# A change to a kernel

A Trainium2 kernel in Tile. Each change is traced through the code before it is run; then its result is given, and at the end why.

## The inputs

From the reference program:

~~~python
D_MODEL = 1024
BATCH = 1
SEQ = 256
DEPTH = 2
GRID_W = 64
CTX_LEN = 256
HEAD_DIM = 128
FNET_GROUPS = 4
FNET_GROUP_DIM = 64
FNET_WIDTH = FNET_GROUPS * FNET_GROUP_DIM
GQA_Q_HEADS = 6
GQA_KV_HEADS = 2
GQA_GROUP = GQA_Q_HEADS // GQA_KV_HEADS
AB_IN_WIDTH = FNET_WIDTH + (GQA_Q_HEADS + 2 * GQA_KV_HEADS) * HEAD_DIM
AB_OUT_WIDTH = FNET_WIDTH + GQA_Q_HEADS * HEAD_DIM
ROPE_THETA = 10000.0
Q_BLOCK = 128
NA_HEADS = 8
NA_WIDTH = NA_HEADS * HEAD_DIM
NA_KH = 8
NA_KW = 16
NA_ROWS_PER_BLOCK = Q_BLOCK // GRID_W
NEG_INF = -1e30
N_EXPERTS = 64
TOP_K = 8
EXPERT_DIM = 256
SHARED_DIM = 256
ROUTE_SCALE = 2.5
MOE_BLOCK = 128
DN_ALPHA = (2 * DEPTH) ** 0.25
DN_BETA = (8 * DEPTH) ** -0.25
N_EVEN = (DEPTH + 1) // 2
N_ODD = DEPTH // 2
LN_EPS = 1e-6
RMS_EPS = 1e-6
kernel_name = "hybrid_fourier_gqa_natten_moe_deepnorm"
_drawn_inputs = setup_inputs
def setup_inputs(seed: int = 0) -> dict:
    key = jax.random.key(seed)
    ks = iter(jax.random.split(key, 32))
    D = D_MODEL
    def nrm(shape, scale):
        return jax.random.normal(next(ks), shape, jnp.float32) * scale
    return {
        "x": nrm((BATCH, SEQ, D), 1.0),
        "c": nrm((BATCH, D), 1.0),
        "ctx": nrm((BATCH, CTX_LEN, D), 1.0),
        "c_ctx": nrm((D,), 1.0),
        "w_mod": nrm((DEPTH, D, 6 * D), 0.5 * D ** -0.5),
        "b_mod": nrm((DEPTH, 6 * D), 0.02),
        "ln1_g": 1.0 + nrm((DEPTH, D), 0.05),
        "ln1_b": nrm((DEPTH, D), 0.02),
        "ln2_g": 1.0 + nrm((DEPTH, D), 0.05),
        "ln2_b": nrm((DEPTH, D), 0.02),
        "ab_w_in": nrm((N_EVEN, D, AB_IN_WIDTH), D ** -0.5),
        "ab_w_fnet": nrm((N_EVEN, FNET_GROUPS, FNET_GROUP_DIM, FNET_GROUP_DIM), FNET_GROUP_DIM ** -0.5),
        "ab_q_norm": 1.0 + nrm((N_EVEN, HEAD_DIM), 0.05),
        "ab_k_norm": 1.0 + nrm((N_EVEN, HEAD_DIM), 0.05),
        "ab_w_out": nrm((N_EVEN, AB_OUT_WIDTH, D), AB_OUT_WIDTH ** -0.5 * DN_BETA),
        "na_w_in": nrm((N_ODD, D, 3 * NA_WIDTH), D ** -0.5),
        "na_rpb": nrm((N_ODD, NA_HEADS, 2 * NA_KH - 1, 2 * NA_KW - 1), 0.5),
        "na_w_out": nrm((N_ODD, NA_WIDTH, D), NA_WIDTH ** -0.5 * DN_BETA),
        "moe_w_router": nrm((DEPTH, D, N_EXPERTS), D ** -0.5),
        "moe_bias": nrm((DEPTH, N_EXPERTS), 0.01),
        "moe_w_gate": nrm((DEPTH, N_EXPERTS, D, EXPERT_DIM), D ** -0.5),
        "moe_w_up": nrm((DEPTH, N_EXPERTS, D, EXPERT_DIM), D ** -0.5),
        "moe_w_down": nrm((DEPTH, N_EXPERTS, EXPERT_DIM, D), EXPERT_DIM ** -0.5 * DN_BETA),
        "sh_w_gate": nrm((DEPTH, D, SHARED_DIM), D ** -0.5),
        "sh_w_up": nrm((DEPTH, D, SHARED_DIM), D ** -0.5),
        "sh_w_down": nrm((DEPTH, SHARED_DIM, D), SHARED_DIM ** -0.5 * DN_BETA),
    }
def setup_inputs(seed=0):
    import zlib
    import numpy as np
    out = dict(_drawn_inputs(seed))
    spreads = {}
    factors = {'ctx': 3.64, 'ab_q_norm': 8.0, 'ab_k_norm': 8.0, 'na_rpb': 8.0}
    for name, (base, spread) in spreads.items():
        noise = np.random.default_rng([zlib.crc32(name.encode()), seed]).standard_normal(out[name].shape)
        drawn = base * np.exp(spread * noise) if base else spread * noise
        out[name] = __import__('jax').numpy.asarray(drawn.astype(out[name].dtype))
    for name, factor in factors.items():
        out[name] = (out[name] * factor).astype(out[name].dtype)
    return out
~~~

## The kernel

This version passes the check below. Parts that the changes do not touch are left out, as marked.

~~~python
import math
from contextlib import ExitStack, nullcontext
from itertools import chain
import numpy as np
import concourse.bass as bass
import concourse.tile as tile
from concourse import mybir
from concourse.bass import ds
from concourse._compat import with_exitstack
F32 = mybir.dt.float32
F32R = mybir.dt.float32r
BF = mybir.dt.bfloat16
I32 = mybir.dt.int32
AF = mybir.ActivationFunctionType
OP = mybir.AluOpType
# ... lines 16 to 18 left out
D = 1024
# ... lines 20 to 22 left out
NJ = 8
# ... lines 24 to 95 left out
def tile_block(ctx: ExitStack, tc: tile.TileContext, I, out):
    nc = tc.nc
    V, A, G, T, S = nc.vector, nc.scalar, nc.gpsimd, nc.tensor, nc.sync
    const = ctx.enter_context(tc.tile_pool(name="const", bufs=1))
    wp = ctx.enter_context(tc.tile_pool(name="wp", bufs=1))
    keep = ctx.enter_context(tc.tile_pool(name="keep", bufs=1))
    pp = ctx.enter_context(tc.tile_pool(name="pp", bufs=8, space=PSUM))
    dp = ctx.enter_context(tc.tile_pool(name="dp", bufs=1, space=DRAM))
    def bank(dt=F32):
        return pp.tile([128, 512], dt, name="bank", tag="bank")
# ... lines 106 to 113 left out
    def k4(shape, name="k4", dt=F32):
        return keep.tile(shape, dt, name=name, tag="k4", bufs=NK4)
    def k2(shape, name="k2", dt=F32):
        return keep.tile(shape, dt, name=name, tag="k2", bufs=5)
    def t8(shape, name="t8", dt=F32R):
        return keep.tile(shape, dt, name=name, tag="t8", bufs=4)
# ... lines 120 to 129 left out
    class Stream:
        def __init__(self, ahead):
            self.items, self.n_load, self.n_work, self.ahead = [], 0, 0, ahead
        def add(self, load, work):
# ... lines 134 to 160 left out
    acc = {}
# ... lines 162 to 168 left out
    G.iota(it, pattern=[[1, 512]], base=-int(FAR), channel_multiplier=0, allow_small_or_imprecise_dtypes=True)
    ib = const.tile([128, 160], BF, name="ib")
    G.iota(ib, pattern=[[1, 160]], base=1, channel_multiplier=0, allow_small_or_imprecise_dtypes=True)
    pid = const.tile([128, 1], F32, name="pid")
    G.iota(pid, pattern=[[1, 1]], base=0, channel_multiplier=1, allow_small_or_imprecise_dtypes=True)
    dif = k2([128, 128], "dif")
    G.iota(dif, pattern=[[1, 128]], base=0, channel_multiplier=-1, allow_small_or_imprecise_dtypes=True)
    ub = const.tile([128, 128], BF, name="ub")
    V.tensor_scalar(ub, dif, 0.0, None, op0=OP.is_gt)
# ... lines 178 to 205 left out
    for l in range(2):
        raw.append(const.tile([128, 7, 2, NJ], F32, name=f"raw{l}"))
        par.append(const.tile([128, 8 + 2 * l, NJ], F32, name=f"par{l}"))
# ... lines 209 to 212 left out
    def busy(n):
        p = bank()
        for _ in range(n):
            T.matmul(p[:, :128], onesf, onesf, start=True, stop=True)
# ... lines 217 to 232 left out
    def mod_columns(l, s, p, wait=False):
        def copy():
            m = k2([128, 512], "mods")
            A.copy(m, p)
            pend_mod.append(lambda: V.reduce_sum(raw[l][:, s // 2, :, (s % 2) * 4:(s % 2) * 4 + 4], group_rows(m), axis=AX.X))
# ... lines 238 to 279 left out
    def mod_stream(st, l, slices, done, alloc=w8, wait=False):
        stt = {}
        def item(s, h):
            def load():
                w = alloc([128, 4, 512])
                S.dma_start(w, mwt[l, :, 4 * h:4 * h + 4, s * 512:s * 512 + 512])
                return w
# ... lines 287 to 294 left out
        def last(w):
# ... lines 296 to 346 left out
    def rsqrt(y, v, t):
        V.tensor_scalar(t.bitcast(I32), v.bitcast(I32), 1, None, op0=OP.arith_shift_right)
        V.tensor_scalar(y.bitcast(I32), t.bitcast(I32), -1.0, float(0x5f3759df - 2 ** 31), op0=OP.mult, op1=OP.add)
        V.tensor_scalar(v, v, 0.5, None, op0=OP.mult)
        for _ in range(3):
            V.tensor_mul(t, y, y)
            V.tensor_mul(t, t, v)
            V.scalar_tensor_tensor(y, t, 1.5, y, op0=OP.subtract, op1=OP.mult)
    class Stats:
        def __init__(self, pool, n, bufs=1):
            self.mv = pool.tile([128, n, 2], F32, name="mv", tag=f"mv{n}", bufs=bufs)
            self.rs = pool.tile([128, 3, n], F32, name="rs", tag=f"rs{n}", bufs=bufs)
            self.pool, self.n = pool, n
        def of(self, xs, root=False):
            for t, x in enumerate(xs):
                st = self.pool.tile([128, 2, 6], F32, name="st", tag="st", bufs=2)
                for k in range(2):
                    V.bn_stats(st[:, k], x[:, k * 512:k * 512 + 512])
                V.bn_aggr(self.mv[:, t], st.rearrange("p a b -> p (a b)"))
            y, v, t = [self.rs[:, k] for k in range(3)]
            V.tensor_scalar(v, self.mv[:, :, 1], EPS, None, op0=OP.add)
            if root:
                A.activation(t, self.mv[:, :, 1], AF.Sqrt, bias=epst)
                V.reciprocal(y, t)
                V.tensor_mul(t, y, y)
                V.scalar_tensor_tensor(t, t, -0.5, v, op0=OP.mult, op1=OP.mult)
                self.last = V.scalar_tensor_tensor(y, t, 1.5, y, op0=OP.add, op1=OP.mult)
            else:
                rsqrt(y, v, t)
            return self
        def __getitem__(self, t):
            return self.mv[:, t, 0:1], self.rs[:, 0, t:t + 1]
    def softmax(p, nk, mixp, scale, bias=None):
# ... lines 380 to 384 left out
        V.tensor_scalar(mx[:, 1:2], mx[:, 0:1], -scale, None, op0=OP.mult)
        A.activation(ps[:, :nk], p[:, :nk], AF.Exp, bias=mx[:, 1:2], scale=scale, accum_out=mx[:, 2:3])
        V.reciprocal(mx[:, 3:4], mx[:, 2:3])
        V.tensor_scalar(ps[:, :nk], ps[:, :nk], mx[:, 3:4], None, op0=OP.mult)
        return ps
    def transpose_P(ps, nk, PT, q0):
# ... lines 391 to 394 left out
        order["PT"] = A.copy(PT[:, :n, q0:q0 + 128], p[:, :nk].rearrange("p (n q) -> p n q", q=128))
    order = {}
    def behind():
        return tc.issue_after(order["PT"].ins) if "PT" in order else nullcontext()
    def w_parts(shape, src, eng=V):
        wh, wl = k4(shape, "wh", F32R), k4(shape, "wl", F32R)
        order["parts"] = split(wh, wl, src, eng)
        return wh, wl
    ready_parts = {}
    def prefetch(w, jj, eng=V):
        if (id(w), jj) not in ready_parts:
            ready_parts[id(w), jj] = w_parts([128, 2, 512], two(w, jj), eng)
    def project(w, out_mm, tick, n=4, eng=V, nxt=None, within=None):
        ps = [bank() for _ in range(n)]
        for jj in range(0, NJ, 2):
            prefetch(w, jj, eng)
            wh, wl = ready_parts.pop((id(w), jj))
            if nxt:
                if jj + 2 < NJ:
                    prefetch(w, jj + 2, eng)
                elif nxt() is not None:
                    prefetch(nxt(), 0, eng)
# ... lines 417 to 424 left out
        def f(p, i, j, wh, wl):
            sl = slice(i * 128, i * 128 + 128)
            mm3(p, h(0, j, sl), h(1, j, sl), wh, wl, j == 0, j == NJ - 1)
        return f
    def channel_major(h, n):
        def f(p, i, j, wh, wl):
            c = slice(i * 128, i * 128 + 128)
            xh, xl = h(0, j, slice(0, n)), h(1, j, slice(0, n))
            mm3(p[:, :n], wh[:, c], wl[:, c], xh, xl, j == 0, j == NJ - 1)
# ... lines 434 to 438 left out
    def w_out_split(store, n, q, w):
        if q == 0:
            store[n] = [halves("wo", F32R) for _ in range(2)]
        hi, lo = [two(o, 2 * q) for o in store[n]]
        split(hi, lo, w, G)
    def mixer_ab(mp, st):
# ... lines 445 to 450 left out
        xt.extend(load_x(t) for t in range(4))
# ... lines 452 to 456 left out
        def mod_quarter(k):
            p = bank()
            for h_, w in enumerate(wm.pop(k)):
                if k == 0:
                    busy((10, 5)[h_])
                mod_mm(p, w.rearrange("p j s n -> p j (s n)"), range(4 * h_, 4 * h_ + 4))
            m = k2([128, 512], "mods")
            with tc.issue_after(order["parts"][0].ins) if k else nullcontext():
                A.copy(m, p)
            def later():
                q = group_rows(m)
                for a in range(2):
                    order["quarter"] = V.reduce_sum(raw[0][:, a, :, 2 * k:2 * k + 2], q[:, :, 2 * a:2 * a + 2], axis=AX.X)
                mod_affine(0, slice(2 * k, 2 * k + 2))
            pend_mod.append(later)
        mod_quarter(0)
        prefetch(ws[2], 0)
        busy(3)
# ... lines 475 to 479 left out
        busy(6)
        gn = mp.tile([128, 2, 128], F32, name="gn")
        for q, nm in enumerate(("ab_q_norm", "ab_k_norm")):
            ap = I[nm][0]
            G.dma_start(gn[:, q], bass.AP(tensor=ap.tensor, offset=ap.offset, ap=[[0, 128], [1, 128]]))
        cs = k2([128, 2, 2, 128], "cs")
        with tc.issue_after(order["quarter"].ins):
            V.memset(cs[:, 0, 0, 0:1], 0.0)
        G.dma_start(cs, I["rope"].rearrange("(t p) k d -> p t k d", p=128))
        cg = k4([128, 2, 2, 2, 128], "cg")
        gsw = gn.rearrange("p q (h a i) -> p q h a i", h=2, a=2)
        for t in range(2):
            G.tensor_mul(cg[:, t, 0], gn, cs[:, t, 0:1].to_broadcast([128, 2, 128]))
            for q in range(2):
                d = cg[:, t, 1, q].rearrange("p (h a i) -> p h a i", h=2, a=2)
                c_ = cs[:, t, 1].rearrange("p (h a i) -> p h a i", h=2, a=2)
                for a in range(2):
                    G.tensor_mul(d[:, :, a], gsw[:, q, :, 1 - a], c_[:, :, a])
# ... lines 498 to 500 left out
        qkT = [k4([128, 2, 512], "qkT") for _ in range(4)]
        vf = [k4([128, 4, 256], "vf") for _ in range(2)]
        def heads(x, s, q, h0):
            n = 2
            x = x.rearrange("p t (h d) -> p t h d", d=128)
            t1, t2 = [k2([128, 2, n, 128], "tt") for _ in range(2)]
            rr = mp.tile([128, 3, 4], F32, name="rr", tag="rr", bufs=6)
            r0, r1, r2 = [rr[:, k, :2 * n] for k in range(3)]
            for t in range(2):
                for k in range(n):
                    A.activation(t1[:, t, k], x[:, t, k], AF.Square, accum_out=rr[:, 1, t * n + k:t * n + k + 1])
            V.tensor_scalar(r1, r1, 1.0 / HD, EPS, op0=OP.mult, op1=OP.add)
# ... lines 513 to 526 left out
            def later():
# ... lines 528 to 531 left out
                A.copy(qkT[h0 // 2][:, :, s * 256:s * 256 + 256], p.rearrange("p (h q) -> p h q", h=2))
            return later
        def part(n, steps, within=None):
# ... lines 535 to 537 left out
            pj = [k4([128, 2, 512], "pj") for _ in range(2)] if nh == 4 else k4([128, 4, 256], "pj")
            xs = pj if nh == 4 else [pj[:, 0:2], pj[:, 2:4]]
            for t in range(4):
                A.copy(xs[t // 2][:, t % 2], ps[t][:, c0:c0 + nh * 128])
                if n == 0:
                    A.copy(vf[0][:, t], ps[t][:, :256])
                elif n == 2:
                    A.copy(vf[1][:, t], ps[t][:, 256:])
            return [lambda k=k, o=o: heads(xs[k][:, :, o * 128:o * 128 + 256], k, int(n == 2), (0, 2, 6)[n] + o)
                    for k in range(2) for o in range(0, nh, 2)]
        def fourier_0():
# ... lines 549 to 554 left out
            for hf in range(2):
                A.activation(bd[64 * hf:64 * hf + 64, :, :, 64 * hf:64 * hf + 64],
# ... lines 557 to 559 left out
        def fourier_a(gp):
            ab[gp] = k4([128, 2, 2, 256], "ab")
            for s in range(2):
# ... lines 563 to 565 left out
                A.copy(ab[gp][:, :, s, :], p.rearrange("p (k n) -> p k n", k=2))
# ... lines 567 to 578 left out
        def attend(h, s, t, ps):
            n = 4 if s == 0 else 2
            if t == 0:
                PTs[0] = k4([128, 4, 256], "PT")
# ... lines 583 to 595 left out
        def attention(extra):
            sms, late = {}, None
            for i in range(len(units) + 3):
# ... lines 599 to 603 left out
                if late:
                    late()
                late = None
                if 2 <= i < len(units) + 2:
                    late = attend(*units[i - 2], sms.pop(i - 2))
# ... lines 609 to 639 left out
        def pre(fs, k, out):
            return lambda: out.append(fs[k]())
# ... lines 642 to 646 left out
        xt.clear()
        l0 = loads(0)
        lq = part(1, steps(l0[0] + [pre(lk, 0, o1)], [pre(lk, 1, o1)] + l0[1], [run(o1, 0)] + l0[2], [run(o1, 1)] + l0[3]))
        yh, yl = [[t8([128, 4, 512], "yT") for _ in range(2)] for _ in range(2)]
        lq[0], lq[1] = (lambda f: lambda: o2.append(f()))(lq[0]), lq[1]
# ... lines 652 to 654 left out
        lq0 = part(0, steps([pre(lq, 1, o2)], [run(o2, 0), pre(lq, 2, o2)], [lambda: next(att), run(o2, 1), pre(lq, 3, o2)],
                            [lambda: next(att), run(o2, 2)]))
        o3.append(lq0[0]())
        o3.append(lq0[1]())
        fc = k4([128, 1024], "fc")
        dft = fc[:, 0:1024].rearrange("p (t n) -> p t n", t=2)
        cw = k4([128, 1024], "cw")
# ... lines 662 to 665 left out
        zero = k4([128, D], "zero")
        G.memset(zero, 0.0)
# ... lines 668 to 670 left out
        G.dma_start(cd, I["dftc"].rearrange("k a b -> a k b"))
        G.dma_start(wf, I["ab_w_fnet"][0].rearrange("g a b -> a g b"))
        G.memset(bd, 0.0)
        ex.update({2: [run(o2, 3)], 5: [fourier_0], 7: [o3[0], o3[1]], 8: [lambda: fourier_a(0)], 10: [lambda: fourier_b(0)],
                   12: [lambda: fourier_a(1)], 14: [lambda: fourier_b(1)]})
        at = [9 + 6 * n + 2 * q - (q > 1) for n in range(2) for q in range(4)]
# ... lines 677 to 679 left out
        def out_split(k):
            w_out_split(wo, k // 4, k % 4, wl_.pop(k))
            if k + 3 < 8:
                out_load(k + 3)
        for k in range(8):
            if k < 3:
                ex.setdefault(5 + k, []).append(lambda k=k: out_load(k))
            ex.setdefault(at[k], []).append(lambda k=k: out_split(k))
        for _ in att:
            pass
        return (lambda q, j, sl: (yh, yl)[q][j // 4][:, j % 4, sl]), wo
    na = {}
    def preload_na():
        W = I["na_w_in"][0].rearrange("(j p) n -> p j n", p=128)
        def load(c):
            w = halves()
            for h in range(2):
# ... lines 697 to 713 stand in the diff
        st = Stream(2)
        mod_stream(st, 1, range(6, 12), mod_rows,
                   lambda shape: mp.tile(shape, F32, name="mh", tag="mh", bufs=2))
        bt = []
        for t in range(2):
            b = w8([128, 8, 256], name="bias")
            S.dma_start(b, I["na_bias"][t])
            bt.append(b)
# ... lines 722 to 727 left out
        def fill(n, steps):
            steps = iter(steps)
            tick = lambda: next(steps)()
            qT[n] = k4([128, 4, 256], "qT")
            ps = project(na[n], channel_major(h, 256), tick, nxt=lambda: na[2 + n])
            del na[n]
            for i in range(4):
                A.activation(qT[n][:, i], ps[i][:, :256], AF.Copy, scale=SCALE)
            kv[n] = [w8([128, 4, 512], "kv") for _ in range(2)]
            ps = project(na[2 + n], channel_major(h, 512), tick, nxt=lambda: na[4 + n])
            del na[2 + n]
            for i in range(4):
                A.copy(kv[n][0][:, i], ps[i])
            if n == 0:
                na[3] = load(3)
            ps = project(na[4 + n], token_major(h), tick, nxt=lambda: na.get(1))
            del na[4 + n]
            for i in range(4):
                A.copy(kv[n][1][:, i], ps[i])
            if n == 0:
                na[5] = load(5)
# ... lines 749 to 753 left out
        def attend(n, hh, t, ps):
            PT = k4([128, 4, 128], "PT")
            transpose_P(ps, 512, PT, 0)
            def later():
# ... lines 758 to 761 left out
                A.copy(yT[n][:, hh, t * 128:t * 128 + 128], p[:, :128])
            return later
        def attention(units):
            sms, late = {}, None
            for i in range(len(units) + 3):
                if i < len(units):
                    with behind():
                        sms[i] = score(*units[i])
                if late:
                    late()
                late = None
# ... lines 773 to 789 stand in the diff
            for s, jj in a:
                turn(s, jj)
        tail = lambda: next(g, None)
        with tc.issue_after(last[0].ins), tc.issue_after(last[1].ins):
            fill(0, [lambda: turns((0, 2), (0, 3)), lambda: None, lambda: turns((1, 0), (1, 1)),
                     lambda: turns((1, 2), (1, 3))] + [st.tick] * 8)
        del xt[2:]
        yT.extend(k4([128, 4, 256], "yT") for _ in range(2))
# ... lines 798 to 801 left out
        for _ in g:
            pass
# ... lines 804 to 810 left out
        for n in range(2):
            wo.append(halves())
# ... lines 813 to 820 left out
        order.clear()
# ... lines 822 to 826 left out
        def out_of(t, mp, mid):
            pools.append(mp)
# ... lines 829 to 834 left out
            for i, a_ in enumerate(todo):
                if i == 4:
                    mid()
# ... lines 838 to 840 left out
                if 1 < i < 6:
                    with tc.issue_after(order_rows[1].ins):
                        next(aff, None)
            if t:
                for c_ in (kv, qT, bt, yT, wo):
                    c_.clear()
            return pos_.pop(t)
        return out_of
    def norm_h2(l, t, ps, rw_, mp):
        g1, A2, B2, lg, lb = rw_
        if l == 0 and t < 3:
            xt.append(load_x(t + 1))
        x = xt[t]
        for n in range(2):
# ... lines 855 to 857 left out
            V.scalar_tensor_tensor(x[:, sl], x[:, sl], ALPHA, tmp, op0=OP.mult, op1=OP.add)
        mu, rs = Stats(mp, 1, 2).of([x])[0]
        hp = t8([128, NJ, 128], "hp", F32) if l == 0 and t == 3 else k4([128, NJ, 128], "hp")
        hv, bv = hp.rearrange("t j p -> t p j"), B2.rearrange("t (p j) -> t p j", j=NJ)
        for n in range(2 if l == 0 else 1):
            sl, pl_ = (slice(n * 512, n * 512 + 512), slice(n * 64, n * 64 + 64)) if l == 0 else (slice(0, D), slice(0, 128))
            h2 = ps[n] if l == 0 else k4([128, D], "h2")
            V.scalar_tensor_tensor(h2, x[:, sl], mu, A2[:, sl], op0=OP.subtract, op1=OP.mult)
            last = V.scalar_tensor_tensor(hv[:, pl_], h2.rearrange("t (p j) -> t p j", j=NJ), rs, bv[:, pl_],
                                          op0=OP.mult, op1=OP.add)
        G.dma_start(h2d[t * 128:t * 128 + 128, :], hp.rearrange("t j p -> t (j p)"))
        def affine():
            with tc.issue_after(last.ins):
                V.scalar_tensor_tensor(x, x, mu, lg, op0=OP.subtract, op1=OP.mult)
                V.scalar_tensor_tensor(x, x, rs, lb, op0=OP.mult, op1=OP.add)
            if l == 0:
                G.dma_start(xd[t * 128:t * 128 + 128, :], x)
        return hp, affine
    def transpose_h2(hp):
        hT = k4([128, NJ, 128], "h2T")
        for q in range(2):
            p = bank()
            for j in range(4):
                T.transpose(p[:, j * 128:j * 128 + 128], hp[:, q * 4 + j], ident)
            A.copy(hT[:, q * 4:q * 4 + 4], p.rearrange("p (j q) -> p j q", j=4))
# ... lines 883 to 889 stand in the diff
        def load_gu(e, hs=(0, 1)):
            w = [w8([128, NJ, FF]) for _ in hs]
            for h, o in zip(hs, w):
                S.dma_start(o, I[("moe_w_gate", "moe_w_up")[h]][l, e].rearrange("o (p j) n -> p (o j) n", j=NJ))
            return w
        def load_dn(d_ap, tile=w8):
            w = tile([128, 2, D])
            S.dma_start(w, d_ap.rearrange("o (p j) n -> p (o j) n", j=2))
            return w
        def expert_dn(c, e):
# ... lines 900 to 902 left out
            wd = [k4([128, D], "dn"), mp.tile([128, D], F32, name="dnx")]
# ... lines 904 to 907 left out
        def experts(cs):
# ... lines 909 to 912 left out
            for h in range(2):
                for c, e in zip(new, es):
                    have[c][0].extend(load_gu(e, (h,)))
            for c, e in zip(new, es):
                have[c][1] = early.pop(c, None) or expert_dn(c, e)
# ... lines 918 to 926 left out
        for nm in ("sh_w_gate", "sh_w_up"):
            w = w8([128, NJ, FF])
            S.dma_start(w, I[nm][l].rearrange("(p j) n -> p j n", j=NJ))
            sh.append(w)
# ... lines 931 to 934 left out
        def route(t, hp):
            if l and t:
                busy(4)
            h2T.append(transpose_h2(hp))
            if l:
                h2p[t] = [k4([128, NJ, 128], "h2p", F32R) for _ in range(2)]
                A.copy(h2p[t][0], hp)
                G.tensor_sub(h2p[t][1], hp, h2p[t][0].bitcast(F32))
# ... lines 943 to 947 left out
            A.activation(sg, p[:, :NE], AF.Sigmoid)
# ... lines 949 to 956 left out
            V.scalar_tensor_tensor(sg, sg, 1.0, M[:, t], op0=OP.mult, op1=OP.mult, accum_out=ss[:, 0:1])
            V.reciprocal(ss[:, 1:2], ss[:, 0:1])
            V.tensor_scalar(sg, sg, ss[:, 1:2], RSCALE, op0=OP.mult, op1=OP.mult)
# ... lines 960 to 962 left out
        def route_T(t):
            p = bank()
            T.transpose(p[:NE, :128], sgs.pop(t), ident)
            A.copy(wT[:, t], p[:NE, :128])
# ... lines 967 to 972 left out
        G.memset(wt, 0.0)
        for t in range(nt):
            V.tensor_copy(wt[:, t, :NE, 3], pid.to_broadcast([128, NE]))
            G.memset(wt[:, t, :NE, 4], t * 128.0 - FAR)
        def running(dst, m, lo=0, hi=NE):
# ... lines 978 to 983 left out
            V.scalar_tensor_tensor(dst[:, :, lo:hi], p[:, :nt * NE].rearrange("p (t e) -> p t e", t=nt)[:, :, lo:hi],
                                   1.0, m[:, :, lo:hi], op0=OP.add, op1=OP.mult)
# ... lines 986 to 990 left out
        def ranks():
# ... lines 992 to 995 left out
            V.scalar_tensor_tensor(rk[:, 0:1], p[:NE, 0:1], rkc[l][:, 0:1], rkc[l][:, 1:2], op0=OP.mult, op1=OP.add)
# ... lines 997 to 1028 left out
        def token_index(i_, t_, e_):
            V.tensor_scalar(e_, t_, 0.0, pid[:t_.shape[0]], op0=OP.is_equal, op1=OP.mult)
            V.scalar_tensor_tensor(i_, t_, FAR, e_, op0=OP.add, op1=OP.add)
        def slot_info(sl, w_, t_, i_):
            V.reduce_sum(w_, sl[:, :, 0:3], axis=AX.X)
            V.tensor_add(t_, sl[:, :, 3], sl[:, :, 4])
            if l:
                V.tensor_scalar(i_, t_, FAR, None, op0=OP.add)
# ... lines 1037 to 1045 left out
        def slots(j0, j1):
# ... lines 1047 to 1049 left out
            def marks(j):
                ohs[j] = []
                for t in range(nt):
# ... lines 1053 to 1056 left out
                    ohs[j].append(oh)
# ... lines 1058 to 1069 left out
            for j in range(j0, j1):
# ... lines 1071 to 1076 left out
                for t, oh in enumerate(ohs.pop(j)):
# ... lines 1078 to 1088 left out
        def act(p, w):
            a = mp.tile([128, FF], F32, name="a", tag="k1", bufs=4)
            s = mp.tile([128, FF], F32, name="s", tag="k1", bufs=4)
            order["act"] = A.activation(s, p[:, :FF], AF.Silu)
            V.scalar_tensor_tensor(a, s, w, p[:, FF:], op0=OP.mult, op1=OP.mult)
            return a
        def act_sigmoid(p):
            a = mp.tile([128, FF], F32, name="a", tag="k1", bufs=4)
            s = mp.tile([128, FF], F32, name="s", tag="k1", bufs=4)
            A.activation(s, p[:, :FF], AF.Sigmoid)
# ... lines 1099 to 1101 left out
        def act_T(a, passes):
# ... lines 1103 to 1106 left out
            if passes == 4:
                aT = mp.tile([128, 2, 128], F32, name="aT", tag="k1", bufs=4)
                A.copy(aT, src)
# ... lines 1110 to 1115 left out
        def segments(segs):
# ... lines 1117 to 1119 left out
            for k, (c, lane, m, off) in enumerate(segs):
                w = 2 if all(sg_[1] % 2 == 0 and sg_[2] % 2 == 0 for sg_ in segs) else 1
                for i in range(lane, lane + m, w):
                    out.append((k, slice(32 * i, 32 * (i + w)), {"tile_position": (0, 32 * i)}))
            return out
        def gate_up(xT, ws, segs, mid=lambda: None):
            p = bank()
            for q in range(2):
# ... lines 1128 to 1131 left out
                if q == 0:
                    mid()
            return p
        def down(aT, ws, segs):
            ps = []
            for n in range(2):
# ... lines 1138 to 1143 left out
                ps.append(p)
            return ps
        def gu_parts(w, k):
            shape = [128, 4, FF]
            if k == 2:
                p = t8([128, 2] + shape[1:], "parts")
                wh, wl = p[:, 0], p[:, 1]
            else:
                wh, wl = k4(shape, "wh", F32R), k4(shape, "wl", F32R)
# ... lines 1153 to 1163 left out
        def down3(aT, w):
            ps = [bank(), bank()]
            for j in range(2):
                wh, wl = w_parts([128, D], w[1][:, j, :], V)
# ... lines 1168 to 1171 left out
        def shared_expert(t):
# ... lines 1173 to 1180 left out
            if l and t == 0:
                busy(6)
            aT = act_T(a, 4)
            yield
            acc[t] = k4([128, D], f"acc{t}")
            for n, p in enumerate(down(aT, [shared], [0])):
                V.tensor_copy(acc[t][:, n * 512:n * 512 + 512], p)
            yield
        if l == 0:
            xgs = [k4([128, D], f"xg{i}") for i in range(2)]
            for x in xgs:
                V.memset(x, 0.0)
        def both(xs, j0, xT):
            for k in range(2):
# ... lines 1195 to 1206 stand in the diff
                    return V.tensor_add(acc[t][:, r], acc[t][:, r], p)
                tmp = k2([128, 512], "tmp")
                V.tensor_mul(tmp, p, g2s[0][:, r])
                (G if l and r.start else V).tensor_add(xt[t][:, r], xt[t][:, r], tmp)
            return add_x
        def add_g2(t, r, p):
            V.tensor_add(xt[t][:, r], xt[t][:, r], p)
        def gather(x, idx_col):
            G.indirect_dma_start(out=x, out_offset=None, in_=h2d[:n2, :],
                                 in_offset=bass.IndirectOffsetOnAxis(ap=idx_col, axis=0),
                                 bounds_check=n2 - 1, oob_is_err=False)
        def slots_T(x, passes):
            if passes == 3:
                xT = [k4([128, NJ, 128], "xT", F32R) for _ in range(2)]
            else:
                xT = k4([128, NJ, 128], "xT")
            parts = [lambda j, sl, x=x: x[:, j, sl] for x in (xT if passes == 3 else [xT])]
            yield parts if passes == 3 else parts[0]
            for q in range(2):
# ... lines 1226 to 1231 left out
                else:
                    A.copy(xT[:, q * 4:q * 4 + 4], src)
                yield
        def gather_mm(j0):
# ... lines 1236 to 1242 left out
            xT = [k4([128, 4, 256], "xT") for _ in range(2)]
            n = len(two) * 128
            yield xT
            for q in range(4):
# ... lines 1247 to 1253 left out
                A.copy(xT[q // 2][:, q % 2 * 2:q % 2 * 2 + 2, :n],
# ... lines 1255 to 1261 left out
        def place(ps, t_col, times=None, ss=None):
            yy = t8([128, 2, D], "yy")
# ... lines 1264 to 1271 left out
        def send(j, ps):
            y = t8([128, D], "yd", F32)
            A.copy(y[:, :512], ps[0])
            V.tensor_copy(y[:, 512:], ps[1])
            for k, (c, lane, m, off) in enumerate(jobs[j]):
                i_ = (idx2 if k else idx)[:32 * m, j:j + 1]
                G.indirect_dma_start(out=accd[k][:, :], out_offset=bass.IndirectOffsetOnAxis(ap=i_, axis=0),
                                     in_=y[32 * lane:32 * (lane + m)], in_offset=None, compute_op=OP.add)
        def fetch(t):
            for a in accd:
                y = k4([128, D], "ad")
                G.dma_start(y, a[t * 128:t * 128 + 128, :])
                V.tensor_add(acc[t], acc[t], y)
        add = {0: lambda t, r, p: V.tensor_add(acc[t][:, r], acc[t][:, r], p)}
        def scatter(grp, order=[(t, n) for t in range(nt) for n in range(2)]):
            for t, n in order:
# ... lines 1288 to 1293 left out
                add[0](t, r, p)
# ... lines 1295 to 1299 left out
        def overflow():
# ... lines 1301 to 1315 left out
            V.tensor_scalar(rk[:, 4:5], p[:NE, 0:1], -FAR, None, op0=OP.add)
# ... lines 1317 to 1329 left out
            V.tensor_scalar(nbase, it[:, :MAXB], FAR, None, op0=OP.add)
            V.tensor_sub(nbase, nbase, p[:, 128:128 + MAXB])
            V.tensor_scalar(nbase, nbase, 128.0, None, op0=OP.mult)
            yield
        def root_table():
            with tc.issue_after(order["act"].ins):
                A.activation(warm, epst, AF.Sqrt)
        def last_job(j, sc, g2, add_x):
# ... lines 1338 to 1340 left out
            for h in range(2):
                for w, e in zip(wgu, es):
                    w.extend(load_gu(e, (h,)))
            wd = [w8([128, 2, D]) for _ in es]
# ... lines 1345 to 1348 left out
            xT = xs.pop(j)
            ss = tokens(tok[:, j:j + 1])
            def two_pieces():
                next(sc)
                next(sc)
            p = gate_up(xT, [[w] for w in wgu], segs, two_pieces)
            for _ in sc:
                pass
# ... lines 1357 to 1359 left out
            add[0] = add_g2
            for _ in scatter([place(ps, None, g2, ss)], [(t, n) for n in range(2) for t in range(nt)]):
                pass
            add[0] = add_x
        def overflow_blocks():
            n_blk = nc.values_load(nbk[0:1, 0:1], min_val=0, max_val=MAXB)
            with tc.For_i(0, n_blk) as i:
# ... lines 1367 to 1372 left out
                V.tensor_scalar(pc, opos[:, :, r].rearrange("p t o -> p (t o)"), nbase[:, ds(i, 1)], None,
                                op0=OP.subtract)
                wc = mp.tile([128, nt, 5], BF, name="wc", tag="wc")
                V.tensor_copy(wc, wt[:, :, r, :].rearrange("p t o k -> p t (o k)"))
                p = bank()
                for t in range(nt):
                    oh = mp.tile([128, 128], BF, name="oh", tag="oh", bufs=2 * nt)
                    V.tensor_scalar(oh, ib[:, :128], pc[:, t:t + 1], None, op0=OP.is_equal)
                    T.matmul(p[:, :5], oh, wc[:, t, :], start=t == 0, stop=t == nt - 1)
                w1 = mp.tile([128, 1], F32, name="w1", tag="w1")
                t1 = mp.tile([128, 1], F32, name="tk1", tag="tk1")
                i1 = mp.tile([128, 1], I32, name="i1", tag="i1")
# ... lines 1385 to 1391 stand in the diff
                xT = next(tr)
                for _ in tr:
                    pass
                p = gate_up(xT, [w], [0])
                for _ in scatter([place(down(act_mul(p, w1, 4), [w], [0]), t1)]):
                    pass
                stats()
        passes = []
        for sg_ in jobs:
            passes.append(3 if l == 0 and len(sg_) == 1 and len(passes) > 2 else 4)
        grp, sc = [], iter(())
        over = overflow()
        LA = 3 if l == 0 else 2
        with tc.manual_schedule(engines={mybir.EngineType.SP, mybir.EngineType.PE}):
            hps, h2p, have = {}, {}, {}
            def static(c):
                have[c] = [load_gu(slice(c, c + 1)), load_dn(I["moe_w_down"][l, c:c + 1], lambda shape: t8(shape, "dn", F32))]
# ... lines 1409 to 1413 left out
            def route_step(t):
                if t not in routes:
                    routes[t] = route(t, hps.pop(t))
                next(routes[t])
            lag = 2 if l == 0 else 1
            if l == 0:
                xt.append(load_x(0))
            for t in range(nt):
                if t % 2 == 0:
                    rw_ = [modrow(l, nm, t // 2) for nm in ("g1", "A2", "B2")] + lgb
                ps = out_of(t, mp, (lambda: route_step(t - lag)) if t >= lag else lambda: None)
# ... lines 1425 to 1446 left out
            if l == 0:
# ... lines 1448 to 1471 left out
                for _ in tr:
                    pass
                next(rank)
                sh_step(3)
            else:
# ... lines 1477 to 1490 left out
                for _ in gm:
                    pass
# ... lines 1493 to 1495 left out
            for j in range(njob - l):
# ... lines 1497 to 1500 left out
                if j == njob - 1:
                    g2s = [modrow(l, "g2", s) for s in range(nt // 2)]
                    for t in range(nt):
                        xt[t] = k4([128, D], f"xr{t}")
                        S.dma_start(xt[t], xd[t * 128:t * 128 + 128, :])
# ... lines 1506 to 1509 left out
                xT = xs.pop(j)
# ... lines 1511 to 1513 left out
                if j == njob - 1:
                    for _ in sc:
                        pass
                    pre()
                p = pre_p.pop(j, None) or (gate_up3(xT, ws[0]) if passes[j] == 3 else gate_up(xT, ws, segs))
                if l and j == 0:
                    pre_p[1] = gate_up(xs[1], [have[sg_[0]] for sg_ in jobs[1]], jobs[1])
                a = act(p, wsl[:, j:j + 1])
# ... lines 1522 to 1527 stand in the diff
                        sh_step(1)
                        slots_until(3)
                        gm = gather_mm(2)
                        both(xs, 2, next(gm))
                        for _ in gm:
                            pass
                        experts((NS, NS + 1))
                        pre_p[2] = gate_up(xs[2], [have[sg_[0]] for sg_ in jobs[2]], jobs[2])
# ... lines 1536 to 1544 left out
                for _ in range(n_piece // 2):
                    next(sc, None)
# ... lines 1547 to 1551 left out
                for _ in range(n_piece - n_piece // 2):
                    next(sc, None)
                ps = down3(aT, ws[0]) if passes[j] == 3 else down(aT, ws, segs)
                if j == 0:
                    for _ in rank:
                        pass
# ... lines 1558 to 1564 left out
                if l and j == njob - 2:
                    for _ in sc:
                        pass
                    add_x = add[0] = fold(g2s)
                if j in sent:
                    send(j, ps)
                else:
                    grp.append(place(ps, tok[:, j:j + 1]))
# ... lines 1573 to 1575 left out
                if len(grp) >= n_grp or j >= njob - 2:
                    for _ in sc:
                        pass
                    sc, grp = scatter(grp), []
            if l:
                last_job(njob - 1, sc, g2s[0], add_x)
                stats()
            else:
# ... lines 1584 to 1600 stand in the diff
    def normalize(st, xs):
        for t, x in enumerate(xs):
            mu, rs = st[t]
            V.tensor_scalar(x, x, mu, rs, op0=OP.subtract, op1=OP.mult)
    def ln2_affine0():
        lg, lb = rows(I["ln2_g"][0], 128), rows(I["ln2_b"][0], 128)
        yield
        for t in range(2):
            V.tensor_mul(xt[t], xt[t], lg)
            yield
            V.tensor_add(xt[t], xt[t], lb)
            yield
    def finish1(st, lg, lb):
        def part(t, r):
            mu, rs = st[t]
            x = xt[t][:, r]
            V.scalar_tensor_tensor(x, x, mu, lg[:, r], op0=OP.subtract, op1=OP.mult)
            return V.scalar_tensor_tensor(x, x, rs, lb[:, r], op0=OP.mult, op1=OP.add)
        nm = const.tile([128, 1], F32, name="nm1")
        mu, rs = st[1]
        x = xt[1][:, 512:]
        V.tensor_scalar(nm, mu, rs, -1.0, op0=OP.mult, op1=OP.mult)
        A.activation(x, x, AF.Identity, bias=nm, scale=rs)
        G.tensor_mul(x, x, lg[:, 512:])
        G.tensor_add(x, x, lb[:, 512:])
        with tc.issue_after(part(0, slice(0, D)).ins):
            S.dma_start(out[0, 0:128, :], xt[0])
            part(1, slice(0, 512))
        S.dma_start(out[0, 128:256, :], xt[1])
    st = Stream(3)
    xt = []
    mix0 = ExitStack()
    mp = mix0.enter_context(tc.tile_pool(name="mix0", bufs=1))
# ... lines 1634 to 1637 left out
    def out0(t, mp, mid):
        ps = [bank(), bank()]
        sl = slice(t * 128, t * 128 + 128)
        for j in range(NJ):
            if j == 6:
                mid()
            for n in range(2):
                mm3(ps[n], yT(0, j, sl), yT(1, j, sl), row(wo[n][0], j), row(wo[n][1], j), j == 0, j == NJ - 1)
# ... lines 1646 to 1652 stand in the diff
    with tc.tile_pool(name="moe1", bufs=1) as mp:
        st, lgb = moe(1, out1, 2, mp)
        finish1(st, *lgb)
def _shape_constants():
    c = {}
    for l, pl in enumerate(PLANS):
        cols = np.zeros((128, 2, NE), np.float32)
        cols[:, 0] = pl.rank
# ... lines 1661 to 1663 left out
        for j, segs in enumerate(pl.jobs):
            c0 = min(s[0] for s in segs)
            for col, lane, n, _ in segs:
# ... lines 1667 to 1686 left out
def _head(a):
    h = np.zeros((128, 384), np.float32)
    h[:, 0:128] = np.eye(128)
    for l, parts in enumerate(([a["c"][0], a["c_ctx"], a["b_mod"][0], a["ln1_g"][0], a["ln1_b"][0]],
                               [a["b_mod"][1], a["ln1_g"][1], a["ln1_b"][1], a["ln2_g"][0], a["ln2_b"][0]])):
        h[:80, 128 + l * 128:256 + l * 128] = np.concatenate(parts).reshape(80, 128)
    return h
def _bias_layout(rpb):
# ... lines 1695 to 1699 left out
    rs = np.clip(qr - kh // 2, 0, rows - kh)
    cs = np.clip(qc - kw // 2, 0, cols - kw)
    ok = ((qr[None, :] >= rs[:, None]) & (qr[None, :] < rs[:, None] + kh)
# ... lines 1703 to 1709 left out
def kernel(**inputs):
# ... lines 1711 to 1717 left out
    arrays, I = {}, {}
    for n, a in host.items():
        arrays[f"in_{n}_dram"] = a
        I[n] = nc.dram_tensor(f"in_{n}_dram", a.shape, mybir.dt.from_np(a.dtype), kind="ExternalInput").ap()
    out = nc.dram_tensor("out_0_dram", (1, NTOK, D), F32, kind="ExternalOutput").ap()
# ... lines 1723 to 1726 left out
~~~

## The check

Each version is built for the chip and then run in the instruction-level simulator with its race detector on. The run must end, and the outputs must be finite and agree with the reference within bounds. A version can fail by a data race, a semaphore race, a deadlock, NaN or inf, wrong values, a read of memory that it has not written, or a refusal by the build. The simulator fills memory that was never written with NaN and refuses most reads of bytes that still belong to an earlier tile. Tile gives a tile its slot at its first write; tiles of one tag take their slots in the order in which the code first writes them, while other ready work may be reordered; a deadlock over slots is found when the kernel is built.

## Change 1, to the kernel above

~~~diff
--- before.py
+++ after.py
@@ -697,17 +697,18 @@
                 S.dma_start(w[h], W[:, 4 * h:4 * h + 4, c * 512:c * 512 + 512])
             return w
         na["load"] = load
+        na[0] = load(0)
         m = [halves() for _ in range(2)]
         for s in range(2):
             for h in range(2):
                 S.dma_start(m[s][h], mwt[1, :, 4 * h:4 * h + 4, 2048 + s * 512:2560 + s * 512])
-        na[0] = load(0)
         na["mod"] = m
     def mods_na():
         m = na.pop("mod")
         for s in range(2):
             mod_slice(1, 4 + s, m[s])
         mod_flush()
+        busy(14)
     def mixer_na(mp):
         load = na.pop("load")
         na[2], na[4], na[1] = load(2), load(4), load(1)
@@ -773,17 +774,16 @@
                 if 2 <= i < len(units) + 2:
                     late = attend(*units[i - 2], sms.pop(i - 2))
                 yield
-        busy(3)
         for jj in range(2):
             last = turn(0, jj)
-        busy(3)
-        prefetch(na[0], 0)
+        busy(10)
         with tc.issue_after(last[0].ins), tc.issue_after(last[1].ins):
+            prefetch(na[0], 2)
+            ahead = order["parts"][1]
+            prefetch(na[0], 4, G)
+        with tc.issue_after(ahead.ins):
             fold_ctx()
-            prefetch(na[0], 2)
-            prefetch(na[0], 4, G)
-        with tc.issue_after(last[1].ins):
-            normalize(Stats(mp, 2).of(xt[2:]), xt[2:])
+            normalize(Stats(mp, 2).of(xt[2:], True), xt[2:])
         order.clear()
         g = attention([(0, hh, t) for hh in range(4) for t in range(2)])
         def turns(*a):
@@ -883,7 +883,7 @@
         return hT
     h2d = dp.tile([512, D], F32, name="h2d")
     xd = dp.tile([512, D], F32, name="xd")
-    def moe(l, out_of, nt, mp, pre=lambda: None, post=lambda: None):
+    def moe(l, out_of, nt, mp, pre=lambda: None, mid=lambda: None, post=lambda: None):
         n2 = nt * 128
         pl = PLANS[l]
         NS = pl.ahead
@@ -1195,12 +1195,18 @@
                 xs[j0 + k] = lambda j, sl, k=k: xT[j // 4][:, j % 4, k * 128 + sl.start:k * 128 + sl.stop]
         after = []
         x_stats = Stats(mp, 2)
+        xn = []
         def stats():
             x_stats.of(xt[0:2], True)
+            if l == 0:
+                xn.extend(k4([128, D], "xn") for _ in range(2 - len(xn)))
+                for t in range(2):
+                    mu, rs = x_stats[t]
+                    order["xn"] = V.tensor_scalar(xn[t], xt[t], mu, rs, op0=OP.subtract, op1=OP.mult)
         def fold(g2s):
             for t in range(2):
                 V.tensor_mul(acc[t], acc[t], g2s[0])
-                V.tensor_add(xt[t], xt[t], acc[t])
+                order["fold"] = V.tensor_add(xt[t], xt[t], acc[t])
             g2c.extend(g2s[1:])
             def add_x(t, r, p):
                 if t > 1:
@@ -1385,7 +1391,7 @@
                 sl1 = mp.tile([128, 1, 5], F32, name="sl1", tag="sl1")
                 V.tensor_copy(sl1[:, 0], p[:, :5])
                 slot_info(sl1, w1, t1, i1)
-                x1 = k4([128, D], "x1")
+                x1 = t8([128, D], "x1", F32)
                 V.memset(x1, 0.0)
                 gather(x1, i1)
                 tr = slots_T(x1, 4)
@@ -1522,6 +1528,8 @@
                 if j == njob - 1:
                     root_table()
                     add[0] = fold(g2s)
+                    with tc.issue_after(order["fold"].ins):
+                        mid()
                 if l:
                     if j == 0:
                         next(rank)
@@ -1584,17 +1592,24 @@
                 for _ in range(4):
                     next(sc)
                 stats()
-                with tc.issue_after(x_stats.last.ins):
-                    for _ in sc:
-                        pass
+                add_x = add[0]
+                late.append(t8([128, 2, D], "late", F32))
+                add[0] = lambda t, r, p: A.copy(late[0][:, t - 2, r], p)
+                for _ in sc:
+                    pass
+                add[0] = add_x
             if l:
                 after.extend(spread(lnc[:, k]) for k in range(2))
             post()
         overflow_blocks()
+        if l == 0:
+            xt[:2] = xn
         return x_stats, after
-    g2c = []
+    g2c, late = [], []
     def fold_ctx():
+        y = late.pop()
         for t in (2, 3):
+            V.tensor_add(acc[t], acc[t], y[:, t - 2])
             V.tensor_mul(acc[t], acc[t], g2c[0])
             V.tensor_add(xt[t], xt[t], acc[t])
         g2c.clear()
@@ -1646,7 +1661,7 @@
         return ps
     mix0.close()
     with tc.tile_pool(name="moe0", bufs=1) as mp:
-        normalize(moe(0, out0, 4, mp, preload_na, mods_na)[0], xt[:2])
+        moe(0, out0, 4, mp, preload_na, lambda: prefetch(na[0], 0), mods_na)
     with tc.tile_pool(name="mix1", bufs=1) as mp:
         with tc.manual_schedule(engines={mybir.EngineType.SP, mybir.EngineType.PE}):
             out1 = mixer_na(mp)
~~~

### Trace

1. Hunks in order.
 - `preload_na`: `na[0] = load(0)` moves ahead of the four `m` loads. `mods_na` gains `busy(14)` (one PSUM bank).
 - `mixer_na`: two `busy(3)` become `busy(10)`. `prefetch(na[0], 0)` leaves. Prefetches 2 and 4 come before `fold_ctx`, which follows `ahead`. `Stats.of` uses `root=True`.
 - `moe` gains the parameter `mid`, placed before `post`.
 - `stats()` at l == 0 writes two new k4 tiles `xn`. `fold` records `order["fold"]`.
 - `x1` moves from k4 to t8.
 - `mid()` runs after `fold` at j == njob-1.
 - The last scatter's t = 2, 3 pieces go by `A.copy` into a t8 tile `late`.
 - `xt[:2] = xn` comes after the overflow loop. `fold_ctx` adds `late`. The call site drops `normalize`.

2. Load order. Does anything read `m` or `na[0]` under a name not yet written? `load` returns `w`, filled by `S.dma_start(w[h], ...)`, and `na[0]` is set inside `pre()`. At j == njob-1 the code runs `for _ in sc: pass`, then `pre()`, then `gate_up`, then `act`, then `fold`, then `mid()`. So `na[0]` exists when `lambda: prefetch(na[0], 0)` runs. `m` is still popped in `mods_na`, called by `post()` after that. SP is under `manual_schedule`, so `na[0]` now takes slots before `m`, and it is the first one needed.

3. Could the early prefetch close a ring over slots? The parts `wh`, `wl` wait for the first `na[0]` DMA, which waits for a weight slot. It comes from a tile that earlier PE work releases, and `gate_up` of the last job is written before `mid()`. Later k4 tiles stand behind `wh`/`wl` in first-write order. A ring would need `na[0]`'s slots to be held by weights used only after such a k4 tile. Moving `na[0]` ahead of four `m` buffers gives it the earlier slots. The w8 count and `NK4` are left out, so this is not fully decided, though no printed line makes the ring.

4. k4 pressure. New holders are `wh`, `wl` from `mid`, and `xn[0]`, `xn[1]` from `stats`. Still live are xr0..3, acc2, acc3 and the two `g2s` rows: twelve tiles. In the overflow loop, `x1` leaves k4 and `slots_T(x1, 4)` takes one `xT`. After the loop, xr0 and xr1 have no more readers because `xt[:2] = xn`, so xn takes their place. In `mixer_na`, prefetches 2 and 4 add four, as before. `NK4` is not printed; the total cannot be formed.

5. t8 pressure, four slots. At the last job `for _ in sc: pass` drained the older group, so the final `grp` carries one `yy` (j = njob-2 had emptied it by the `j >= njob - 2` clause). `late` makes two live. In the overflow loop: `late`, `x1`, and the `yy` from `place` make three. `late` stays until `fold_ctx` pops it. The `[128, 2, D]` F32 tile is 8192 bytes per partition, equal to `yT` `[128, 4, 512]`, so the tag does not grow. This fits.

6. Is every byte of `late` written before `fold_ctx` reads it? `scatter` has default order (0,0),(0,1),(1,0),(1,1),(2,0),(2,1),(3,0),(3,1). A fresh `sc` is made just before the `else:` branch, and four `next(sc)` take the first four pieces; the `stats()` right after them needs exactly those adds. The remaining pieces call the lambda with t - 2 = 0, 0, 1, 1 and both halves `r`. The yield inside `scatter` is left out; one per piece fits this use. `add[0]` is looked up at call time, so the new lambda takes effect, and each reaches the ScalarE, which may read PSUM and write fp32 to SBUF.

7. Is the sum the same? Earlier `add_x` with t > 1 did `V.tensor_add(acc[t][:, r], acc[t][:, r], p)`. Now `late` holds p and `fold_ctx` adds it before multiplying by `g2c[0]`. Overflow blocks use the restored `add_x` and add to `acc[2]`, `acc[3]` directly. Addition commutes up to rounding. This matches.

8. Does overflow see un-normalized tokens? `xt[0:2]` are never overwritten by the normalization now; `add_x` in the loop adds to `xt`, then the loop's `stats()` recomputes `mv`, `rs` and `xn` from the new `xt`. `xn.extend(... range(2 - len(xn)))` creates two tiles on the first call and none in the loop. With zero trips the first result stands. `xt[:2] = xn` then gives `ln2_affine0` normalized rows, what the dropped `normalize` gave. At l == 1 the guard skips all this, so `finish1` still normalizes once.

9. Name and order entries. `late` is defined at `g2c, late = [], []` before `moe` is called; the `late` in both `attention` functions is their own local. `mid` at l == 1 would need j == njob-1, and the loop ends at `njob - l`, so it never runs. `order["fold"]` is set in `fold` on the line before its use. `ahead = order["parts"][1]` follows a prefetch of key (na[0], 2), which nothing prefetched earlier, so it is that split's result; `split`'s body is left out. `issue_after` adds edges only to later instructions on one engine, so no backward edge arises.

10. `ready_parts` for key 0: `mid` fills it, `project` pops it in `fill(0)`. `na[0]` remains in the dict, so its id is not reused. `prefetch` inside `project` skips keys already present. Good.

11. `Stats.of(..., True)`: `A.activation(t, var, AF.Sqrt, bias=epst)`, reciprocal, then one Newton step: t = y*y, t = t*(-0.5)*v, y = (t+1.5)*y. With v = var + EPS this is the correct step. The Trainium skill's ScalarE page measures sqrt within 58 ULP over [1,2), and the step squares that error away.

12. The busy matmuls: `start=True, stop=True` into one bank with no reader, on PE alone; each `start=True` overwrites, so nothing accumulates across tiles. Tile orders the next user of that bank.

13. Races: all new accesses go through tiles (`late`, `xn`, `x1`), whose RAW and WAR dependencies are tracked. The in-place `acc[t]` add is V to V, element by element.

14. Weighing. No fault found on the printed lines. What remains open is slot deadlock through the hidden `NK4` and weight-slot counts with the longer-held `wh`, `wl`, `xn`; relocating `x1` and loading `na[0]` first both reduce it. The riskiest new access is `fold_ctx` reading `y[:, t - 2]`, closed by the scatter's remaining four pieces under the `A.copy` lambda. The forecast is a pass, with deadlock as the leading alternative.

Verdict before the run: it passes the check (chance of passing: 77 in 100).

### Result

The version passed the check. It also gave the right result on a Trainium2 chip.

## Why change 1 passed

A near version deadlocked:

~~~text
DeadlockException: Deadlock detected!
Tile bank_9471 (needed by I-9429, BassTileLoopBlock from kernel.py::1372) is waiting for a slot of tag 'bank' (without tag= or offset=, a tile's tag is its name) of pool 'pp' (bufs=8); only 4 of that tag's slots are held (by bank_9353, bank_9356, bank_9359, bank_9362), but this control-flow block can't start until as many are free as its body uses.
If the tiles on a line above must be live at the same time, raise bufs= for their tag or give some of them another tag.
  line 1738, in kernel: with tile.TileContext(nc) as tc:
~~~

From that version to this one:

~~~diff
--- before.py
+++ after.py
@@ -1594,5 +1594,6 @@
                 stats()
                 add_x = add[0]
-                add[0] = lambda t, r, p: late.append(lambda: V.tensor_add(acc[t][:, r], acc[t][:, r], p))
+                late.append(t8([128, 2, D], "late", F32))
+                add[0] = lambda t, r, p: A.copy(late[0][:, t - 2, r], p)
                 for _ in sc:
                     pass
@@ -1607,8 +1608,7 @@
     g2c, late = [], []
     def fold_ctx():
-        for f in late:
-            f()
-        late.clear()
+        y = late.pop()
         for t in (2, 3):
+            V.tensor_add(acc[t], acc[t], y[:, t - 2])
             V.tensor_mul(acc[t], acc[t], g2c[0])
             V.tensor_add(xt[t], xt[t], acc[t])
~~~

The place most easily broken is the tail of the last scatter. Its remaining pieces (t = 2, 3, two halves each) produce four PSUM banks whose results `fold_ctx()` uses only in `mixer_na`, after `overflow_blocks()`.

In the near version, `late.append(lambda: V.tensor_add(acc[t][:, r], acc[t][:, r], p))` postponed each read of `p` past the overflow loop. Four banks stayed held, matching the message's "only 4 of that tag's slots are held". The message states the rule: the control-flow block "can't start until as many are free as its body uses". Four free of `bufs=8` were too few, while the only readers that could release the others were written after the loop.

Here `add[0] = lambda t, r, p: A.copy(late[0][:, t - 2, r], p)`, drained by `for _ in sc: pass` before `post()` and `overflow_blocks()`, moves each bank into SBUF. Nothing after the loop needs those banks. The waiting data costs one of four `t8` slots; with the loop's `x1` and one `yy` that makes three. `V.tensor_add(acc[t], acc[t], y[:, t - 2])` restores the sum before the `g2c[0]` multiply.

The trace in hindsight. The forecast was right, but the main risk was closed only in passing. Step 6 showed that each late piece reaches `A.copy` before `fold_ctx` reads `late`, yet tested it only for unwritten bytes, and step 14 named that read as the riskiest access. No step asked how many PSUM banks the overflow loop needs free.



Recounted: four late pieces, twelve k4 tiles in step 4, 8192 bytes per partition, three t8 tiles. Steps 3 and 4 left `NK4` and the weight slots open; step 6 guessed one yield per piece; step 9 leaned on the unseen body of `split`. The pass settles the slot doubts of steps 3 and 4: the build found no deadlock.

To carry over. When a change postpones the read of a PSUM tile, check whether a runtime loop stands between its write and that read: as the message puts it, the loop can't start until as many slots of the tag are free as its body uses; if too few are left, one cure is to copy the data to SBUF before the loop, as here, and count the slots of the tag that receives it.
